# Residual stream re-tiled by column chunk, one block-transpose helper for all callers, and issue-order hints on its vector transposes

A Trainium2 kernel in Tile, reviewed for correctness before it was run.

## The reference

~~~python
import math
import jax, jax.numpy as jnp
from jax import lax
import numpy as np
D_MODEL = 2048
BATCH = 1
SEQ = 256
DEPTH = 1
MEM_LEN = 256
CONV_CH = D_MODEL // 2
CONV_WIDTH = 31
DA_HEADS = 4
DA_HEAD_DIM = 128
DA_QK = DA_HEADS * 2 * DA_HEAD_DIM
DA_WIDTH = DA_HEADS * 2 * DA_HEAD_DIM
XA_HEADS = 4
XA_HEAD_DIM = D_MODEL // 8
XA_WIDTH = XA_HEADS * XA_HEAD_DIM
N_BRANCH = 3
D_FF = 4 * D_MODEL
ROPE_THETA = 10000.0
Q_BLOCK = 128
NORM_EPS = 1e-6
IN_SIZES = (2 * CONV_CH, DA_QK, DA_QK, DA_WIDTH, XA_WIDTH, N_BRANCH * D_MODEL)
D_IN = sum(IN_SIZES)
kernel_name = "hybrid_conformer_diffattn_memxattn_gated"
def lambda_init_fn(layer_idx):
    return 0.8 - 0.6 * math.exp(-0.3 * layer_idx)
def rmsnorm(x, g):
    xf = x.astype(jnp.float32)
    y = xf * lax.rsqrt(jnp.mean(xf * xf, axis=-1, keepdims=True) + NORM_EPS)
    return (y * g.astype(jnp.float32)).astype(x.dtype)
def layernorm(x, g, b):
    xf = x.astype(jnp.float32)
    mu = jnp.mean(xf, axis=-1, keepdims=True)
    var = jnp.mean(jnp.square(xf - mu), axis=-1, keepdims=True)
    y = (xf - mu) * lax.rsqrt(var + NORM_EPS)
    return (y * g.astype(jnp.float32) + b.astype(jnp.float32)).astype(x.dtype)
def rope_tables(positions):
    inv_freq = 1.0 / (ROPE_THETA ** (jnp.arange(0, DA_HEAD_DIM, 2, dtype=jnp.float32) / DA_HEAD_DIM))
    ang = positions.astype(jnp.float32)[..., None] * inv_freq
    return jnp.cos(ang), jnp.sin(ang)
def apply_rope(t, cos, sin):
    c = cos[:, :, None, None, :].astype(t.dtype)
    s = sin[:, :, None, None, :].astype(t.dtype)
    t1, t2 = jnp.split(t, 2, axis=-1)
    return jnp.concatenate([t1 * c - t2 * s, t2 * c + t1 * s], axis=-1)
def conformer_branch(u_glu, w_dw, b_dw, g_ln, b_ln, w_out):
    a, b = jnp.split(u_glu, 2, axis=-1)
    u = a * jax.nn.sigmoid(b)
    u = lax.conv_general_dilated(
        u, w_dw[:, None, :].astype(u.dtype), window_strides=(1,),
        padding=[(CONV_WIDTH - 1, 0)],
        dimension_numbers=("NWC", "WIO", "NWC"),
        feature_group_count=CONV_CH) + b_dw
    u = jax.nn.silu(layernorm(u, g_ln, b_ln))
    return u @ w_out
def diff_attention(q, k, v, lam, lambda_init, g_subln, w_out):
    bsz, seq = q.shape[0], q.shape[1]
    scale = DA_HEAD_DIM ** -0.5
    outs = []
    for blk in range(seq // Q_BLOCK):
        q0 = blk * Q_BLOCK
        kv_len = q0 + Q_BLOCK
        qb = q[:, q0:kv_len]
        kb = k[:, :kv_len]
        vb = v[:, :kv_len]
        s = jnp.einsum("bqhmd,bkhmd->bhmqk", qb, kb).astype(jnp.float32) * scale
        mask = (q0 + jnp.arange(Q_BLOCK))[:, None] >= jnp.arange(kv_len)[None, :]
        s = jnp.where(mask, s, -jnp.inf)
        p = jax.nn.softmax(s, axis=-1)
        a = p[:, :, 0] - lam * p[:, :, 1]
        outs.append(jnp.einsum("bhqk,bkhe->bqhe", a.astype(vb.dtype), vb))
    o = jnp.concatenate(outs, axis=1)
    o = rmsnorm(o, g_subln) * (1.0 - lambda_init)
    return o.reshape(bsz, seq, DA_WIDTH) @ w_out
def memory_cross_attention(xq, mem_n, w_kv, w_out):
    bsz, seq = xq.shape[0], xq.shape[1]
    q = xq.reshape(bsz, seq, XA_HEADS, XA_HEAD_DIM)
    kv = mem_n @ w_kv
    k, v = jnp.split(kv, 2, axis=-1)
    k = k.reshape(bsz, -1, XA_HEADS, XA_HEAD_DIM)
    v = v.reshape(bsz, -1, XA_HEADS, XA_HEAD_DIM)
    s = jnp.einsum("bshd,bmhd->bhsm", q, k).astype(jnp.float32) * (XA_HEAD_DIM ** -0.5)
    p = jax.nn.softmax(s, axis=-1)
    o = jnp.einsum("bhsm,bmhd->bshd", p.astype(v.dtype), v)
    return o.reshape(bsz, seq, XA_WIDTH) @ w_out
def setup_inputs(seed: int = 0) -> dict:
    key = jax.random.key(seed)
    ks = jax.random.split(key, 32)
    f32 = jnp.float32
    def nrm(k, shape, fan_in):
        return jax.random.normal(k, shape, f32) * (fan_in ** -0.5)
    def gain(k, shape):
        return 1.0 + 0.01 * jax.random.normal(k, shape, f32)
    L = DEPTH
    return {
        "x": jax.random.normal(ks[0], (BATCH, SEQ, D_MODEL), f32),
        "mem": jax.random.normal(ks[1], (BATCH, MEM_LEN, D_MODEL), f32),
        "positions": jnp.arange(SEQ, dtype=jnp.int32)[None, :]
                     + jax.random.randint(ks[2], (BATCH, 1), 0, 1024, dtype=jnp.int32),
        "g_mix": gain(ks[3], (L, D_MODEL)),
        "w_in": nrm(ks[4], (L, D_MODEL, D_IN), D_MODEL),
        "w_dw": nrm(ks[5], (L, CONV_WIDTH, CONV_CH), CONV_WIDTH),
        "b_dw": 0.01 * jax.random.normal(ks[6], (L, CONV_CH), f32),
        "g_conv_ln": gain(ks[7], (L, CONV_CH)),
        "b_conv_ln": 0.01 * jax.random.normal(ks[8], (L, CONV_CH), f32),
        "w_conv_out": nrm(ks[9], (L, CONV_CH, D_MODEL), CONV_CH),
        "lambda_q1": 0.1 * jax.random.normal(ks[10], (L, DA_HEAD_DIM), f32),
        "lambda_k1": 0.1 * jax.random.normal(ks[11], (L, DA_HEAD_DIM), f32),
        "lambda_q2": 0.1 * jax.random.normal(ks[12], (L, DA_HEAD_DIM), f32),
        "lambda_k2": 0.1 * jax.random.normal(ks[13], (L, DA_HEAD_DIM), f32),
        "g_subln": gain(ks[14], (L, 2 * DA_HEAD_DIM)),
        "w_da_out": nrm(ks[15], (L, DA_WIDTH, D_MODEL), DA_WIDTH),
        "g_mem": gain(ks[16], (L, D_MODEL)),
        "w_mem_kv": nrm(ks[17], (L, D_MODEL, 2 * XA_WIDTH), D_MODEL),
        "w_xa_out": nrm(ks[18], (L, XA_WIDTH, D_MODEL), XA_WIDTH),
        "w_mix_out": nrm(ks[19], (L, D_MODEL, D_MODEL), D_MODEL),
        "g_mlp": gain(ks[20], (L, D_MODEL)),
        "w_up": nrm(ks[21], (L, D_MODEL, D_FF), D_MODEL),
        "w_down": nrm(ks[22], (L, D_FF, D_MODEL), D_FF),
        "g_final": gain(ks[23], (D_MODEL,)),
    }
def reference(x, mem, positions, g_mix, w_in, w_dw, b_dw, g_conv_ln, b_conv_ln, w_conv_out,
              lambda_q1, lambda_k1, lambda_q2, lambda_k2, g_subln, w_da_out,
              g_mem, w_mem_kv, w_xa_out, w_mix_out, g_mlp, w_up, w_down, g_final):
    bsz, seq = x.shape[0], x.shape[1]
    cos, sin = rope_tables(positions)
    split_idx = [int(v) for v in np.cumsum(IN_SIZES)[:-1]]
    for l in range(DEPTH):
        lambda_init = lambda_init_fn(l)
        h = rmsnorm(x, g_mix[l])
        proj = h @ w_in[l]
        u_glu, q_da, k_da, v_da, q_xa, gate_pre = jnp.split(proj, split_idx, axis=-1)
        y_conv = conformer_branch(u_glu, w_dw[l], b_dw[l], g_conv_ln[l], b_conv_ln[l], w_conv_out[l])
        q = apply_rope(q_da.reshape(bsz, seq, DA_HEADS, 2, DA_HEAD_DIM), cos, sin)
        k = apply_rope(k_da.reshape(bsz, seq, DA_HEADS, 2, DA_HEAD_DIM), cos, sin)
        v = v_da.reshape(bsz, seq, DA_HEADS, 2 * DA_HEAD_DIM)
        lam = (jnp.exp(jnp.sum(lambda_q1[l].astype(jnp.float32) * lambda_k1[l].astype(jnp.float32)))
               - jnp.exp(jnp.sum(lambda_q2[l].astype(jnp.float32) * lambda_k2[l].astype(jnp.float32)))
               + lambda_init)
        y_da = diff_attention(q, k, v, lam, lambda_init, g_subln[l], w_da_out[l])
        mem_n = rmsnorm(mem, g_mem[l])
        y_xa = memory_cross_attention(q_xa, mem_n, w_mem_kv[l], w_xa_out[l])
        gates = jax.nn.sigmoid(gate_pre).reshape(bsz, seq, N_BRANCH, D_MODEL)
        merged = gates[:, :, 0] * y_conv + gates[:, :, 1] * y_da + gates[:, :, 2] * y_xa
        x = x + merged @ w_mix_out[l]
        h2 = rmsnorm(x, g_mlp[l])
        x = x + jnp.square(jax.nn.relu(h2 @ w_up[l])) @ w_down[l]
    return rmsnorm(x, g_final)
_first_inputs = setup_inputs
def setup_inputs(seed=0):
    import zlib
    import numpy as np
    out = dict(_first_inputs(seed))
    spreads = {}
    factors = {'g_mix': 6.774,
     'b_dw': 38.006,
     'g_conv_ln': 200.0,
     'b_conv_ln': 200.0,
     'g_subln': 200.0,
     'g_mem': 59.265,
     'g_mlp': 168.595,
     'g_final': 191.256}
    for name, (base, spread) in spreads.items():
        noise = np.random.default_rng([zlib.crc32(name.encode()), seed]).standard_normal(out[name].shape)
        drawn = base * np.exp(spread * noise) if base else spread * noise
        out[name] = __import__('jax').numpy.asarray(drawn.astype(out[name].dtype))
    for name, factor in factors.items():
        out[name] = (out[name] * factor).astype(out[name].dtype)
    return out
_narrow_inputs = setup_inputs
def setup_inputs(seed=0):
    out = dict(_narrow_inputs(seed))
    wider = {'g_conv_ln': 8.7, 'b_conv_ln': 9.01, 'g_subln': 7.79, 'g_mlp': 5.58, 'g_final': 6.49}
    for name, times in wider.items():
        mean = out[name].mean()
        out[name] = (mean + times * (out[name] - mean)).astype(out[name].dtype)
    return out
_drawn_inputs = setup_inputs
def setup_inputs(seed=0):
    import zlib
    import numpy as np
    out = dict(_drawn_inputs(seed))
    spreads = {}
    factors = {}
    for name, (base, spread) in spreads.items():
        noise = np.random.default_rng([zlib.crc32(name.encode()), seed]).standard_normal(out[name].shape)
        drawn = base * np.exp(spread * noise) if base else spread * noise
        out[name] = __import__('jax').numpy.asarray(drawn.astype(out[name].dtype))
    for name, factor in factors.items():
        out[name] = (out[name] * factor).astype(out[name].dtype)
    return out
~~~

## The kernel before

This version passed the check below.

~~~python
from contextlib import ExitStack, nullcontext
import numpy as np
import concourse.bass as bass
import concourse.tile as tile
from concourse import mybir
from concourse.masks import make_identity
from concourse._compat import with_exitstack
F32 = mybir.dt.float32
F32R = mybir.dt.float32r
I32 = mybir.dt.int32
U32 = mybir.dt.uint32
AF = mybir.ActivationFunctionType
ALU = mybir.AluOpType
AX = mybir.AxisListType
PSUM = bass.MemoryType.PSUM
P = 128
D = 2048
S = 256
NT = S // P
CH = 1024
TAPS = 31
DH = 128
DFF = 8192
EPS = 1e-6
G = 512
KB = 2
CONV_RATE = 0.6
NORM_RATE = 1.0
WARM = 8
LAMBDA_INIT = 0.8 - 0.6
NEG = -3.0e38
TWO_PI = float(np.nextafter(np.float32(2 * np.pi), np.float32(0)))
def _turn_pieces(n):
    digits = "0.15915494309189533576888376337251436203445964574045644874766734405889679763"
    from fractions import Fraction
    rest = Fraction(digits)
    out = []
    for i in range(n):
        ulp = Fraction(1, 2 ** (14 + 12 * i))
        q = rest // ulp
        out.append(float(q * ulp))
        rest -= q * ulp
    return out
class Act:
    def __init__(self, pool, name, nkt):
        self.name = name
        self.nkt = nkt
        self.pool = pool
        self.hi_u = {}
        self.lo_u = {}
        self.tasks = [None] * nkt
    def _unit(self, d, part, kt):
        u = kt // 8
        if u not in d:
            d[u] = self.pool.tile([P, 8, S], F32R, tag="unit", name=f"{self.name}_{part}{u}")
        return d[u]
    def hi(self, kt, n=1):
        return self._unit(self.hi_u, "hi", kt)[:, kt % 8 : kt % 8 + n, :]
    def lo(self, kt, n=1):
        return self._unit(self.lo_u, "lo", kt)[:, kt % 8 : kt % 8 + n, :]
class Task:
    def __init__(self, gen, rate=1.0):
        self.gen = gen
        self.rate = rate
        self.credit = 0.0
        self.done = False
    def tick(self):
        self.credit += self.rate
        while self.credit > 0.999:
            self.credit -= 1.0
            self.step()
    def step(self):
        if not self.done:
            try:
                next(self.gen)
            except StopIteration:
                self.done = True
    def finish(self):
        while not self.done:
            self.step()
@with_exitstack
def decoder_layer_kernel(
    ctx: ExitStack,
    tc: tile.TileContext,
    x, mem, positions, g_mix, w_in, w_dw, b_dw, g_conv_ln, b_conv_ln, w_conv_out,
    lambda_q1, lambda_k1, lambda_q2, lambda_k2, g_subln, w_da_out,
    g_mem, w_mem_kv, w_xa_out, w_mix_out, g_mlp, w_up, w_down, g_final, inv_freq,
    out,
):
    nc = tc.nc
    x, mem, out = x[0], mem[0], out[0]
    w_in, w_conv_out, w_da_out, w_mem_kv = w_in[0], w_conv_out[0], w_da_out[0], w_mem_kv[0]
    w_xa_out, w_mix_out, w_up, w_down = w_xa_out[0], w_mix_out[0], w_up[0], w_down[0]
    const = ctx.enter_context(tc.tile_pool(name="const", bufs=1))
    units = ctx.enter_context(tc.tile_pool(name="units", bufs=13))
    wpool = ctx.enter_context(tc.tile_pool(name="wpool", bufs=3))
    work = ctx.enter_context(tc.tile_pool(name="work", bufs=2))
    psum = ctx.enter_context(tc.tile_pool(name="psum", bufs=2, space=PSUM))
    mark = [None]
    first_load = []
    lanes = {"t": [], "conv": [], "a0": [], "a1": []}
    def spawn(gen, lane="t", rate=1.0):
        t = Task(gen, rate)
        lanes[lane].append(t)
        return t
    def prune():
        for lane in lanes.values():
            lane[:] = [t for t in lane if not t.done]
    def side_step():
        for lane in lanes.values():
            if lane:
                lane[0].tick()
        prune()
    def later(ins, first):
        tc.add_manual_dep(
            ins.ins, first.ins.name,
            mybir.DependencyInfo(mybir.DependencyClass.NoSync, mybir.DependencyReason.DATA),
            reason="issue order",
        )
    def finish(*tasks):
        for t in tasks:
            if t is not None:
                t.finish()
    ident = const.tile([P, P], F32, name="ident")
    neg_half = const.tile([P, 8], F32, name="neg_half")
    ones = const.tile([P, P], F32, name="ones")
    with tc.high_priority():
        nc.vector.memset(neg_half, -0.5)
        nc.vector.memset(ones, 1.0 / CH)
        make_identity(nc, ident)
        pw = psum.tile([P, P], F32, tag="at", name="pw")
        for _ in range(WARM):
            nc.tensor.matmul(pw, ones, ones, start=True, stop=True)
        warm = const.tile([P, 1], F32, name="warm")
        nc.scalar.activation(warm, neg_half[:, 0:1], AF.Square)
    def transpose(dst, src):
        k = src.shape[0]
        nc.tensor.transpose(dst, src, ident[:k, :k])
    vecs = (("g_mix", g_mix), ("g_mem", g_mem), ("g_mlp", g_mlp), ("b_dw", b_dw),
            ("g_ln", g_conv_ln), ("b_ln", b_conv_ln), ("g_sub", g_subln))
    col = {}
    n_vec = 0
    for nm, ap in vecs:
        col[nm] = n_vec
        n_vec += ap.shape[1] // P
    vec = const.tile([P, n_vec], F32, name="vec")
    rows_a = const.tile([16, P], F32, name="rows_a")
    rows_b = const.tile([n_vec - 16, P], F32, name="rows_b")
    nc.scalar.dma_start(rows_a, g_mix.rearrange("o (c p) -> (o c) p", p=P))
    def columns(rows, c0):
        n = rows.shape[0]
        pv = psum.tile([P, 512], F32, tag="at", name="pv")
        transpose(pv[:, :n], rows)
        nc.vector.tensor_copy(vec[:, c0 : c0 + n], pv[:, :n])
    def vcol(nm, i):
        return vec[:, col[nm] + i : col[nm] + i + 1]
    def rsqrt_of(ss, n, dim, name):
        m = const.tile([P, n], F32, name=name + "_m")
        nc.vector.tensor_scalar(m, ss, 1.0 / dim, EPS, ALU.mult, ALU.add)
        rv = const.tile([P, n], F32, name=name)
        nc.gpsimd.tensor_tensor(rv, m, neg_half[:, :n], op=ALU.pow)
        return rv
    def both(f):
        seen = []
        def g(t, ps):
            seen.append(ps)
            if len(seen) == NT:
                f(seen)
        return g
    def by_tok(a):
        return [a[:, t, :] for t in range(NT)]
    def to_parts(src, dst, kt0, nkt, gname=None):
        for b in range(0, nkt, 2):
            ps = psum.tile([P, 2, S], F32, tag="tr", name="tr")
            for c in range(2):
                for t in range(NT):
                    transpose(ps[:, c, t * P : (t + 1) * P], src[t][:, (b + c) * P : (b + c + 1) * P])
            yield
            k = kt0 + b
            if gname is None:
                nc.scalar.copy(dst.hi(k, 2), ps)
                nc.vector.tensor_tensor(dst.lo(k, 2), ps, dst.hi(k, 2).bitcast(F32), op=ALU.subtract)
            else:
                for c in range(2):
                    g = vcol(gname, k + c)
                    nc.scalar.activation(dst.hi(k + c), ps[:, c : c + 1, :], AF.Copy, scale=g)
                for c in range(2):
                    g = vcol(gname, k + c)
                    nc.vector.scalar_tensor_tensor(
                        dst.lo(k + c), ps[:, c : c + 1, :], g, dst.hi(k + c).bitcast(F32), ALU.mult, ALU.subtract
                    )
            yield
    def block_transpose(src, dst):
        B = 32
        for q in range(P // B):
            for c in range(P // B):
                for t in range(NT):
                    nc.vector.transpose(
                        dst[c * B : (c + 1) * B, :, t * P + q * B : t * P + (q + 1) * B],
                        src[t].rearrange("p (j c k) -> p j c k", c=P // B, k=B)[q * B : (q + 1) * B, :, c, :],
                    )
            yield
    def block_transpose2(src, dst):
        B = 32
        out_v = dst.rearrange("p j (t s) -> p t j s", t=NT)
        in_v = src.rearrange("p t (j c k) -> p t j c k", c=P // B, k=B)
        for q in range(P // B):
            for c in range(P // B):
                nc.vector.transpose(
                    out_v[c * B : (c + 1) * B, :, :, q * B : (q + 1) * B], in_v[q * B : (q + 1) * B, :, :, c, :]
                )
            yield
    def to_parts_dve(src, dst, kt0, gname=None):
        st = work.tile([P, G // P, S], F32, tag="chunk", name="st", bufs=4)
        yield from (block_transpose if isinstance(src, list) else block_transpose2)(src, st)
        for b in range(0, G // P, 2):
            k = kt0 + b
            if gname is None:
                nc.scalar.copy(dst.hi(k, 2), st[:, b : b + 2, :])
                nc.vector.tensor_tensor(dst.lo(k, 2), st[:, b : b + 2, :], dst.hi(k, 2).bitcast(F32), op=ALU.subtract)
            else:
                for c in range(2):
                    nc.scalar.activation(
                        dst.hi(k + c), st[:, b + c : b + c + 1, :], AF.Copy, scale=vcol(gname, k + c)
                    )
                for c in range(2):
                    nc.vector.scalar_tensor_tensor(
                        dst.lo(k + c), st[:, b + c : b + c + 1, :], vcol(gname, k + c),
                        dst.hi(k + c).bitcast(F32), ALU.mult, ALU.subtract,
                    )
            yield
    def transpose_plain(src, dst, kt0, nkt):
        for b in range(0, nkt, 2):
            ps = psum.tile([P, 2, S], F32, tag="tr", name="tr")
            for c in range(2):
                for t in range(NT):
                    transpose(ps[:, c, t * P : (t + 1) * P], src[t][:, (b + c) * P : (b + c + 1) * P])
            yield
            nc.scalar.copy(dst[:, kt0 + b : kt0 + b + 2, :], ps)
            yield
    def group(w, r0, c0, act, evac, prep=None, split=0):
        nkt = act.nkt
        nkb = nkt // KB
        ps = [psum.tile([P, G], F32, tag="acc", name=f"acc{t}", bufs=4) for t in range(NT)]
        def products(t, kt, whi, wlo):
            hi, lo = act.hi(kt)[:, 0, :], act.lo(kt)[:, 0, :]
            tt = slice(t * P, (t + 1) * P)
            c = kt % KB
            nc.tensor.matmul(ps[t], hi[:, tt], whi[:, c, :], start=kt == 0, stop=False)
            nc.tensor.matmul(ps[t], hi[:, tt], wlo[:, c, :], start=False, stop=False)
            return nc.tensor.matmul(ps[t], lo[:, tt], whi[:, c, :], start=False, stop=kt == nkt - 1)
        held = []
        for kb in range(nkb):
            k = kb * KB
            if prep is not None:
                prep(k)
            raw = wpool.tile([P, KB, G], F32, tag="raw", name="raw", bufs=5)
            ld = nc.sync.dma_start(
                raw, w[r0 + k * P : r0 + (k + KB) * P, c0 : c0 + G].rearrange("(c p) n -> p c n", p=P)
            )
            if prep is not None and kb < 2:
                later(ld, first_load[kb])
            whi = wpool.tile([P, KB, G], F32R, tag="whi", name="whi", bufs=4)
            wlo = wpool.tile([P, KB, G], F32R, tag="wlo", name="wlo")
            with tc.high_priority():
                nc.scalar.copy(whi, raw)
                nc.vector.tensor_tensor(wlo, raw, whi.bitcast(F32), op=ALU.subtract)
            if kb >= nkb - split:
                held.append((k, whi, wlo))
                continue
            for c in range(KB):
                finish(act.tasks[k + c])
                for t in range(NT):
                    mark[0] = products(t, k + c, whi, wlo)
            side_step()
        for k, _, _ in held:
            finish(*act.tasks[k : k + KB])
        mm = None
        for t in range(NT):
            with tc.issue_after(mm.ins) if mm is not None else nullcontext():
                for k, whi, wlo in held:
                    for c in range(KB):
                        mm = products(t, k + c, whi, wlo)
            evac(t, ps[t])
    def chunk_squares(xin, ssum, c):
        junk = work.tile([P, G], F32, tag="t2k", name="junk", bufs=4)
        for t in range(NT):
            nc.scalar.activation(junk, xin[:, t, :], AF.Square, accum_out=ssum[:, t, c : c + 1])
        yield
    def load_chunk(src, c, cuts):
        xin = work.tile([P, NT, G], F32, tag="chunk", name="xin", bufs=4)
        n = G // cuts
        for i in range(cuts):
            cols = slice(c * G + i * n, c * G + (i + 1) * n)
            first_load.append(
                nc.sync.dma_start(xin[:, :, i * n : (i + 1) * n], src[:, cols].rearrange("(t p) n -> p t n", p=P))
            )
        return xin
    def sum_rsqrt(ssum, dim, name):
        tot = const.tile([P, NT], F32, name=name + "_t")
        nc.vector.tensor_reduce(tot, ssum, AX.X, ALU.add)
        return rsqrt_of(tot, NT, dim, name)
    xT = Act(units, "xT", 16)
    ss_x = const.tile([P, NT, 4], F32, name="ss_x")
    rinv = {}
    x_parts = {}
    x_squares = []
    def x_prep(k):
        c = k // 4
        if k % 4 == 0:
            xin = load_chunk(x, c, 2 if c == 0 else 1)
            if c == 0:
                columns(rows_a, 0)
            x_parts[c] = Task(to_parts(by_tok(xin), xT, c * 4, 4, "g_mix"))
            x_squares.append(spawn(chunk_squares(xin, ss_x, c)))
        for _ in range(2):
            x_parts[c].step()
    cosT = const.tile([P, NT, DH // 2], F32, name="cosT")
    sinT = const.tile([P, NT, DH // 2], F32, name="sinT")
    taps = const.tile([P, TAPS * 8], F32, name="taps")
    lam = const.tile([P, 1], F32, name="lam")
    gsub = const.tile([P, 2], F32, name="gsub")
    def load_vectors():
        for nm, ap in vecs[1:]:
            r = col[nm] - 16
            nc.sync.dma_start(rows_b[r : r + ap.shape[1] // P, :], ap.rearrange("o (c p) -> (o c) p", p=P))
            yield
        yield
        columns(rows_b, 16)
        yield
    def load_taps():
        pw = psum.tile([P, 512], F32, tag="at", name="pw")
        for h in range(2):
            transpose(pw[:, h * 124 : (h + 1) * 124], dwr[:, h, :])
        nc.vector.tensor_copy(taps, pw[:, : TAPS * 8])
        yield
    def tables():
        nc.vector.tensor_tensor(prod, lams[:, 0:2, :], lams[:, 2:4, :], op=ALU.mult)
        dots = work.tile([P, 2], F32, name="dots", bufs=1)
        nc.vector.tensor_reduce(dots, prod, AX.X, ALU.add)
        ex = work.tile([P, 2], F32, name="ex", bufs=1)
        nc.scalar.activation(ex, dots, AF.Exp)
        yield
        nc.vector.tensor_scalar(lam, ex[:, 0:1], ex[:, 1:2], LAMBDA_INIT, ALU.subtract, ALU.add)
        nc.vector.tensor_scalar_mul(gsub, vec[:, col["g_sub"] : col["g_sub"] + 2], 1.0 - LAMBDA_INIT)
        yield
        H2 = DH // 2
        posf = work.tile([P, NT], F32, name="posf", bufs=1)
        nc.vector.tensor_copy(posf, pos_i)
        tmp = work.tile([P, 8, NT, H2], F32, tag="chunk", name="tmp", bufs=4)
        ang, ah, al, turn = (tmp[:, i] for i in range(4))
        frs = [tmp[:, 4], tmp[:, 5]]
        wholes = [tmp[:, 6].bitcast(I32), tmp[:, 7].bitcast(I32)]
        turns = 0
        for t in range(NT):
            nc.vector.tensor_scalar_mul(ang[:, t, :], invf, posf[:, t : t + 1])
        yield
        nc.vector.tensor_scalar(
            ah.bitcast(U32), ang.bitcast(U32), 0xFFFFF000, None, ALU.bitwise_and
        )
        nc.vector.tensor_tensor(al, ang, ah, op=ALU.subtract)
        yield
        first = True
        for part, n in ((al, 4), (ah, 5)):
            for cst in reversed(_turn_pieces(n)):
                whole, fr = wholes[turns % 2], frs[turns % 2]
                turns += 1
                nc.vector.tensor_scalar(whole, part, cst, None, ALU.mult)
                if first:
                    nc.vector.scalar_tensor_tensor(turn, part, cst, whole, ALU.mult, ALU.subtract)
                    first = False
                else:
                    nc.vector.scalar_tensor_tensor(fr, part, cst, whole, ALU.mult, ALU.subtract)
                    nc.vector.tensor_tensor(turn, turn, fr, op=ALU.add)
                yield
        for dst, shift in ((sinT, 0.0), (cosT, 0.25)):
            whole, fr = wholes[turns % 2], frs[turns % 2]
            turns += 1
            nc.vector.tensor_scalar(whole, turn, shift, None, ALU.add)
            nc.vector.scalar_tensor_tensor(fr, turn, shift, whole, ALU.add, ALU.subtract)
            nc.scalar.activation(dst, fr, AF.Sin, scale=TWO_PI)
            yield
    uT = units.tile([P, 8, S], F32, tag="unit", name="uT")
    conv = units.tile([P, 8, S], F32, tag="unit", name="conv")
    cvT = Act(units, "cvT", 8)
    sig = {}
    def evac_b(g):
        def f(ps):
            sig[g] = work.tile([P, NT, G], F32, tag="chunk", bufs=4, name="sig")
            if g == 0:
                finish(*x_squares)
                rinv["x"] = sum_rsqrt(ss_x, D, "rinv_x")
            for t in range(NT):
                nc.scalar.activation(sig[g][:, t, :], ps[t], AF.Sigmoid, scale=rinv["x"][:, t : t + 1])
        return both(f)
    conv_tasks = []
    def conv_half(g):
        u = sig[g]
        yield from transpose_plain(by_tok(u), uT, g * 4, 4)
        cbs = range(g * 4, g * 4 + 4)
        for d in range(TAPS):
            for cb in cbs:
                i = (TAPS - 1 - d) * 8 + cb
                w = taps[:, i : i + 1]
                if d == 0:
                    ins = nc.vector.tensor_scalar(
                        conv[:, cb, :], uT[:, cb, :], w, vcol("b_dw", cb), ALU.mult, ALU.add
                    )
                else:
                    ins = nc.vector.scalar_tensor_tensor(
                        conv[:, cb, d:], uT[:, cb, : S - d], w, conv[:, cb, d:], ALU.mult, ALU.add
                    )
                later(ins, mark[0])
            yield
    def conv_norm():
        finish(*conv_tasks)
        lnt = work.tile([P, 4, S], F32, tag="chunk", name="lnt", bufs=4)
        var, std, rstd, nwt = (lnt[:, i, :] for i in range(4))
        pm = psum.tile([P, S], F32, tag="tr", name="pm")
        for h in range(2):
            hs = slice(h * P, (h + 1) * P)
            nc.vector.tensor_reduce(nwt[:, hs], conv[:, :, hs].rearrange("p c s -> p s c"), AX.X, ALU.add)
            yield
        nc.tensor.matmul(pm, ones, nwt, start=True, stop=True)
        yield
        for cb in range(8):
            nc.vector.tensor_tensor(conv[:, cb, :], conv[:, cb, :], pm, op=ALU.subtract)
            if cb % 4 == 3:
                yield
        for cb in range(8):
            sq = work.tile([P, S], F32, tag="ln", name="sq", bufs=4)
            nc.scalar.activation(sq, conv[:, cb, :], AF.Square)
            if cb == 0:
                first = sq
            else:
                nc.vector.tensor_tensor(nwt, first if cb == 1 else nwt, sq, op=ALU.add)
            if cb % 2:
                yield
        pvar = psum.tile([P, S], F32, tag="tr", name="pvar")
        nc.tensor.matmul(pvar, ones, nwt, start=True, stop=True)
        yield
        nc.vector.tensor_scalar(var, pvar, EPS, None, ALU.add)
        nc.scalar.activation(std, var, AF.Sqrt)
        yield
        nc.vector.reciprocal(rstd, std)
        yield
        nc.vector.tensor_tensor(nwt, rstd, rstd, op=ALU.mult)
        nc.vector.tensor_tensor(nwt, nwt, var, op=ALU.mult)
        nc.vector.tensor_scalar(nwt, nwt, -0.5, 1.5, ALU.mult, ALU.add)
        nc.vector.tensor_tensor(rstd, rstd, nwt, op=ALU.mult)
        yield
        for cb in range(8):
            nc.vector.tensor_tensor(conv[:, cb, :], conv[:, cb, :], rstd, op=ALU.mult)
            if cb % 4 == 3:
                yield
        for cb in range(8):
            g, b = vcol("g_ln", cb), vcol("b_ln", cb)
            sg = work.tile([P, S], F32, tag="ln", name="sg", bufs=4)
            nc.scalar.activation(sg, conv[:, cb, :], AF.Sigmoid, scale=g, bias=b)
            y = work.tile([P, S], F32, tag="ln", name="y", bufs=4)
            nc.scalar.activation(y, conv[:, cb, :], AF.Identity, scale=g, bias=b)
            yield
            nc.vector.tensor_tensor(y, y, sg, op=ALU.mult)
            nc.scalar.copy(cvT.hi(cb)[:, 0, :], y)
            nc.vector.tensor_tensor(cvT.lo(cb)[:, 0, :], y, cvT.hi(cb)[:, 0, :].bitcast(F32), op=ALU.subtract)
            yield
    def evac_a(g):
        def f(ps):
            for t in range(NT):
                nc.vector.scalar_tensor_tensor(
                    sig[g][:, t, :], ps[t], rinv["x"][:, t : t + 1], sig[g][:, t, :], ALU.mult, ALU.mult
                )
            if g == 0:
                finish(t_vec, t_taps)
            conv_tasks.append(spawn(conv_half(g), "conv", CONV_RATE))
        return both(f)
    memT = Act(units, "memT", 16)
    ss_mem = const.tile([P, NT, 4], F32, name="ss_mem")
    def load_mem(c):
        xin = load_chunk(mem, c, 1)
        yield
        yield from to_parts(by_tok(xin), memT, c * 4, 4, "g_mem")
        yield from chunk_squares(xin, ss_mem, c)
        if c == 3:
            rinv["mem"] = sum_rsqrt(ss_mem, D, "rinv_mem")
        yield
    group(w_in, 0, CH, xT, evac_b(0), prep=x_prep)
    invf = const.tile([P, DH // 2], F32, name="invf")
    later(nc.gpsimd.dma_start(invf, inv_freq.partition_broadcast(P)), mark[0])
    pos_i = const.tile([P, NT], I32, name="pos_i")
    later(nc.gpsimd.dma_start(pos_i, positions.rearrange("o (t p) -> p (o t)", p=P)), mark[0])
    scr = work.tile([P, 8, P], F32, tag="chunk", name="scr", bufs=4)
    dwr, lams, prod = scr[:124, 0:2, :], scr[:, 2:6, :], scr[:, 6:8, :]
    later(
        nc.gpsimd.dma_start(dwr, w_dw[0].rearrange("t (c p) -> (t c) p", p=P).rearrange("(h q) p -> q h p", h=2)), mark[0]
    )
    for i, ap in enumerate((lambda_q1, lambda_q2, lambda_k1, lambda_k2)):
        later(nc.gpsimd.dma_start(lams[:, i, :], ap[0].partition_broadcast(P)), mark[0])
    t_vec = spawn(load_vectors())
    t_taps = spawn(load_taps())
    group(w_in, 0, 0, xT, evac_a(0))
    t_mem = [spawn(load_mem(c)) for c in range(4)]
    memT.tasks = [t_mem[kt // 4] for kt in range(16)]
    group(w_in, 0, CH + G, xT, evac_b(1))
    group(w_in, 0, G, xT, evac_a(1))
    t_norm = spawn(conv_norm(), "conv", NORM_RATE)
    cvT.tasks = [t_norm] * 8
    kxT = units.tile([P, 8, S], F32, tag="unit", name="kxT")
    vx = units.tile([P, NT, CH], F32, tag="unit", name="vx")
    def evac_kx(g):
        def f(ps):
            if g == 0:
                finish(*t_mem)
            kx = work.tile([P, NT, G], F32, tag="chunk", bufs=4, name="kx")
            for t in range(NT):
                nc.scalar.activation(kx[:, t, :], ps[t], AF.Copy, scale=rinv["mem"][:, t : t + 1])
            kx_tasks.append(spawn(block_transpose2(kx, kxT[:, g * 4 : g * 4 + 4, :])))
        return both(f)
    def evac_vx(g):
        def f(ps):
            for t in range(NT):
                nc.scalar.activation(vx[:, t, g * G : (g + 1) * G], ps[t], AF.Copy, scale=rinv["mem"][:, t : t + 1])
        return both(f)
    kx_tasks = []
    t_tables = spawn(tables())
    for g in range(2):
        group(w_mem_kv, 0, g * G, memT, evac_kx(g))
    for g in range(2):
        group(w_mem_kv, 0, CH + g * G, memT, evac_vx(g))
    xqT = units.tile([P, 8, S], F32, tag="unit", name="xqT")
    xq_tasks = []
    def evac_xq(g):
        def f(ps):
            xq = work.tile([P, NT, G], F32, tag="chunk", bufs=4, name="xq")
            for t in range(NT):
                nc.scalar.activation(xq[:, t, :], ps[t], AF.Copy, scale=rinv["x"][:, t : t + 1])
            xq_tasks.append(spawn(block_transpose2(xq, xqT[:, g * 4 : g * 4 + 4, :])))
        return both(f)
    for g in range(2):
        group(w_in, 0, 5120 + g * G, xT, evac_xq(g))
    xaT = Act(units, "xaT", 8)
    def cross_head(h):
        ps = psum.tile([P, NT, S], F32, tag="at", name="xs")
        for t in range(NT):
            for db in range(2):
                nc.tensor.matmul(
                    ps[:, t, :], xqT[:, 2 * h + db, t * P : (t + 1) * P], kxT[:, 2 * h + db, :],
                    start=db == 0, stop=db == 1,
                )
        yield
        nm = work.tile([P, NT], F32, tag="nm", name="xnm")
        nc.vector.tensor_reduce(nm, ps, AX.X, ALU.max)
        nc.vector.tensor_scalar_mul(nm, nm, -1.0 / 16)
        yield
        p = work.tile([P, NT, S], F32, tag="t2k", name="xp", bufs=4)
        z = work.tile([P, NT], F32, tag="z", name="xz")
        for t in range(NT):
            nc.scalar.activation(
                p[:, t, :], ps[:, t, :], AF.Exp, bias=nm[:, t : t + 1], scale=1.0 / 16, accum_out=z[:, t : t + 1]
            )
        yield
        rz = work.tile([P, NT], F32, tag="rz", name="xrz")
        nc.vector.reciprocal(rz, z)
        for t in range(NT):
            nc.scalar.activation(p[:, t, :], p[:, t, :], AF.Copy, scale=rz[:, t : t + 1])
        yield
        pt = psum.tile([P, 2, S], F32, tag="at", name="xpt")
        for mb in range(2):
            for t in range(NT):
                transpose(pt[:, mb, t * P : (t + 1) * P], p[:, t, mb * P : (mb + 1) * P])
        yield
        pT = work.tile([P, 2, S], F32, tag="t2k", name="xpT", bufs=4)
        nc.scalar.copy(pT, pt)
        yield
        po = psum.tile([P, 2, S], F32, tag="at", name="xo")
        for db in range(2):
            for mb in range(2):
                c0 = h * 256 + db * P
                nc.tensor.matmul(po[:, db, :], vx[:, mb, c0 : c0 + P], pT[:, mb, :], start=mb == 0, stop=mb == 1)
        yield
        nc.scalar.copy(xaT.hi(2 * h, 2), po)
        nc.vector.tensor_tensor(xaT.lo(2 * h, 2), po, xaT.hi(2 * h, 2).bitcast(F32), op=ALU.subtract)
        yield
    def cross():
        finish(*kx_tasks, *xq_tasks)
        for h in range(4):
            yield from cross_head(h)
    t_cross = spawn(cross(), "a0")
    xaT.tasks = [t_cross] * 8
    qT = units.tile([P, 8, S], F32, tag="unit", name="qT")
    kT = units.tile([P, 8, S], F32, tag="unit", name="kT")
    vda = units.tile([P, NT, CH], F32, tag="unit", name="vda")
    qk_tasks = []
    def evac_rope(dst, g):
        def f(ps):
            finish(t_tables)
            H2 = DH // 2
            rot = work.tile([P, NT, G], F32, tag="chunk", bufs=4, name="rot")
            for t in range(NT):
                sc = rinv["x"][:, t : t + 1]
                cs = cosT[:, t, :].unsqueeze(1).to_broadcast([P, 8, H2])
                sn = sinT[:, t, :].unsqueeze(1).to_broadcast([P, 8, H2])
                pv8 = ps[t].rearrange("p (a d) -> p a d", d=H2)
                ac = work.tile([P, 8, H2], F32, tag="t2k", name="ropec", bufs=4)
                as_ = work.tile([P, 8, H2], F32, tag="t2k", name="ropes", bufs=4)
                nc.vector.scalar_tensor_tensor(ac, pv8, sc, cs, ALU.mult, ALU.mult)
                nc.vector.scalar_tensor_tensor(as_, pv8, sc, sn, ALU.mult, ALU.mult)
                c2 = ac.rearrange("p (m h) d -> p m h d", h=2)
                s2 = as_.rearrange("p (m h) d -> p m h d", h=2)
                o2 = rot[:, t, :].rearrange("p (m h d) -> p m h d", h=2, d=H2)
                nc.vector.tensor_tensor(o2[:, :, 0, :], c2[:, :, 0, :], s2[:, :, 1, :], op=ALU.subtract)
                nc.vector.tensor_tensor(o2[:, :, 1, :], c2[:, :, 1, :], s2[:, :, 0, :], op=ALU.add)
            qk_tasks.append(spawn(transpose_plain(by_tok(rot), dst, g * 4, 4)))
        return both(f)
    def evac_v(g):
        def f(ps):
            for t in range(NT):
                nc.scalar.activation(vda[:, t, g * G : (g + 1) * G], ps[t], AF.Copy, scale=rinv["x"][:, t : t + 1])
        return both(f)
    for g in range(2):
        group(w_in, 0, 2048 + g * G, xT, evac_rope(qT, g))
    for g in range(2):
        group(w_in, 0, 3072 + g * G, xT, evac_rope(kT, g))
    ready_v = []
    daT = Act(units, "daT", 8)
    def diff_head(h):
        s_sb = []
        sall = work.tile([P, 768], F32, name="score", bufs=2)
        for t in range(NT):
            nk = (t + 1) * P
            ps = psum.tile([P, 2, S], F32, tag="at", name="ds")
            for m in range(2):
                nc.tensor.matmul(
                    ps[:, m, :nk], qT[:, 2 * h + m, t * P : (t + 1) * P], kT[:, 2 * h + m, :nk],
                    start=True, stop=True,
                )
            sc = sall[:, 256 * t : 256 * t + 2 * nk].rearrange("p (m k) -> p m k", m=2)
            nc.scalar.activation(sc, ps[:, :, :nk], AF.Copy, scale=float(DH) ** -0.5)
            nc.gpsimd.affine_select(
                sc[:, :, t * P : nk], sc[:, :, t * P : nk], pattern=[[0, 2], [-1, P]],
                compare_op=ALU.is_ge, fill=NEG, base=0, channel_multiplier=1,
            )
            s_sb.append(sc)
            yield
        nms, zs = [], []
        for t in range(NT):
            nm = work.tile([P, 2], F32, tag="nm", name="dnm")
            nc.vector.tensor_reduce(nm, s_sb[t], AX.X, ALU.max, negate=True)
            nms.append(nm)
        yield
        for t in range(NT):
            z = work.tile([P, 2], F32, tag="z", name="dz")
            for m in range(2):
                nc.scalar.activation(
                    s_sb[t][:, m, :], s_sb[t][:, m, :], AF.Exp, bias=nms[t][:, m : m + 1], accum_out=z[:, m : m + 1]
                )
            zs.append(z)
        yield
        for t in range(NT):
            rz = work.tile([P, 2], F32, tag="rz", name="drz")
            nc.vector.reciprocal(rz, zs[t])
            zs[t] = rz
        for t in range(NT):
            nc.vector.tensor_scalar(
                s_sb[t][:, 1, :], s_sb[t][:, 1, :], zs[t][:, 1:2], lam, ALU.mult, ALU.mult
            )
        for t in range(NT):
            nc.vector.scalar_tensor_tensor(
                s_sb[t][:, 0, :], s_sb[t][:, 0, :], zs[t][:, 0:1], s_sb[t][:, 1, :], ALU.mult, ALU.subtract
            )
        yield
        while not ready_v:
            yield
        blocks = [(0, 0), (1, 0), (1, 1)]
        pt = psum.tile([P, 3, P], F32, tag="at", name="dpt")
        for i, (t, kb) in enumerate(blocks):
            transpose(pt[:, i, :], s_sb[t][:, 0, kb * P : (kb + 1) * P])
        yield
        aT = work.tile([P, 3, P], F32, tag="t2k", name="aT", bufs=4)
        nc.scalar.copy(aT, pt)
        yield
        po = psum.tile([P, NT, S], F32, tag="at", name="do")
        for i, (t, kb) in enumerate(blocks):
            nc.tensor.matmul(
                po[:, t, :], aT[:, i, :], vda[:, kb, h * 256 : (h + 1) * 256], start=kb == 0, stop=kb == t
            )
        yield
        ss = work.tile([P, NT], F32, tag="oss", name="oss")
        o = work.tile([P, NT, S], F32, tag="t2k", name="o", bufs=4)
        for t in range(NT):
            nc.scalar.activation(o[:, t, :], po[:, t, :], AF.Square, accum_out=ss[:, t : t + 1])
        ms = work.tile([P, NT], F32, tag="oms", name="oms")
        nc.vector.tensor_scalar(ms, ss, 1.0 / 256, EPS, ALU.mult, ALU.add)
        ro = work.tile([P, NT], F32, tag="oro", name="oro")
        nc.gpsimd.tensor_tensor(ro, ms, neg_half[:, :NT], op=ALU.pow)
        yield
        for t in range(NT):
            nc.scalar.activation(o[:, t, :], po[:, t, :], AF.Copy, scale=ro[:, t : t + 1])
        yield
        pt2 = psum.tile([P, 2, S], F32, tag="at", name="dot")
        for eb in range(2):
            for t in range(NT):
                transpose(pt2[:, eb, t * P : (t + 1) * P], o[:, t, eb * P : (eb + 1) * P])
        yield
        for eb in range(2):
            kt = 2 * h + eb
            nc.scalar.activation(daT.hi(kt)[:, 0, :], pt2[:, eb, :], AF.Copy, scale=gsub[:, eb : eb + 1])
        for eb in range(2):
            kt = 2 * h + eb
            nc.vector.scalar_tensor_tensor(
                daT.lo(kt)[:, 0, :], pt2[:, eb, :], gsub[:, eb : eb + 1], daT.hi(kt)[:, 0, :].bitcast(F32),
                ALU.mult, ALU.subtract,
            )
        yield
    def diff(h):
        finish(*qk_tasks)
        yield from diff_head(h)
    t_diff = [spawn(diff(h), f"a{h % 2}") for h in range(4)]
    daT.tasks = [t_diff[kt // 2] for kt in range(8)]
    for g in range(2):
        group(w_in, 0, 4096 + g * G, xT, evac_v(g))
    ready_v.append(True)
    gates = {}
    def gate_group(i, c):
        def f(ps):
            gates[i, c] = work.tile([P, NT, G], F32, tag="gate", name="gate", bufs=4)
            for t in range(NT):
                nc.scalar.activation(gates[i, c][:, t, :], ps[t], AF.Sigmoid, scale=rinv["x"][:, t : t + 1])
        group(w_in, 0, 6144 + i * D + c * G, xT, both(f))
    mT = Act(units, "mT", 16)
    NC4 = D // G
    def products(c):
        mg = work.tile([P, NT, G], F32, tag="chunk", bufs=4, name="mg")
        for j, (i, w, act) in enumerate(((2, w_xa_out, xaT), (1, w_da_out, daT), (0, w_conv_out, cvT))):
            def f(ps, i=i, j=j):
                for t in range(NT):
                    gt = gates[i, c][:, t, :]
                    if j == 0:
                        nc.vector.tensor_tensor(mg[:, t, :], ps[t], gt, op=ALU.mult)
                    else:
                        nc.vector.tensor_tensor(gt, ps[t], gt, op=ALU.mult)
                for t in range(NT):
                    gt = gates[i, c][:, t, :]
                    if j > 0:
                        nc.vector.tensor_tensor(mg[:, t, :], mg[:, t, :], gt, op=ALU.add)
            group(w, 0, c * G, act, both(f))
        tk = spawn(to_parts_dve(mg, mT, c * 4))
        mT.tasks[c * 4 : c * 4 + 4] = [tk] * 4
    for c in range(NC4):
        for i in range(3):
            gate_group(i, c)
        products(c)
    x1 = [units.tile([P, D], F32, tag="unit", name=f"x1_{t}") for t in range(NT)]
    for t in range(NT):
        later(nc.gpsimd.dma_start(x1[t], x[t * P : (t + 1) * P, :]), mark[0])
    gfin = units.tile([P, D], F32, tag="unit", name="gfin")
    later(nc.gpsimd.dma_start(gfin, g_final.partition_broadcast(P)), mark[0])
    x1T = Act(units, "x1T", 16)
    ss1 = const.tile([P, NT, 4], F32, name="ss1")
    def squares(src, dst, c):
        for t in range(NT):
            junk = work.tile([P, G], F32, tag="t2k", name="junk", bufs=4)
            nc.scalar.activation(junk, src[t][:, c * G : (c + 1) * G], AF.Square, accum_out=dst[:, t, c : c + 1])
    def x1_task(c):
        yield from to_parts_dve([x1[t][:, c * G : (c + 1) * G] for t in range(NT)], x1T, c * 4, "g_mlp")
        squares(x1, ss1, c)
        if c == NC4 - 1:
            rinv["mlp"] = sum_rsqrt(ss1, D, "rinv_mlp")
        yield
    for c in range(NC4):
        def f(ps, c=c):
            for t in range(NT):
                xs = x1[t][:, c * G : (c + 1) * G]
                nc.vector.tensor_tensor(xs, ps[t], xs, op=ALU.add)
            tk = spawn(x1_task(c))
            x1T.tasks[c * 4 : c * 4 + 4] = [tk] * 4
        group(w_mix_out, 0, c * G, mT, both(f))
    ss2 = const.tile([P, NT, 8], F32, name="ss2")
    def final_scale(t):
        tot = const.tile([P, 1], F32, name=f"tot{t}")
        nc.vector.tensor_reduce(tot, ss2[:, t, :], AX.X, ALU.add)
        rv = rsqrt_of(tot, 1, D, f"rinv_fin{t}")
        for c in range(NC4):
            xs = x1[t][:, c * G : (c + 1) * G]
            if c == NC4 - 1:
                nc.vector.scalar_tensor_tensor(xs, xs, rv, gfin[:, c * G : (c + 1) * G], ALU.mult, ALU.mult)
            elif c % 2 == 1:
                nc.scalar.activation(xs, xs, AF.Copy, scale=rv)
            else:
                nc.vector.tensor_scalar_mul(xs, xs, rv)
            nc.sync.dma_start(out[t * P : (t + 1) * P, c * G : (c + 1) * G], xs)
    for j in range(DFF // D):
        uu = Act(units, f"ff{j}", 16)
        for g in range(4):
            def f(ps, g=g, uu=uu):
                ru = work.tile([P, NT, G], F32, tag="chunk", bufs=4, name="ru")
                for t in range(NT):
                    nc.scalar.activation(ru[:, t, :], ps[t], AF.Relu, scale=rinv["mlp"][:, t : t + 1])
                for t in range(NT):
                    nc.scalar.activation(ru[:, t, :], ru[:, t, :], AF.Square)
                tk = spawn(to_parts_dve(ru, uu, g * 4))
                uu.tasks[g * 4 : g * 4 + 4] = [tk] * 4
            group(w_up, 0, j * D + g * G, x1T, both(f))
        for c in range(NC4):
            last = j == DFF // D - 1
            H = G // 2
            def f(t, ps, c=c, last=last):
                xs = x1[t][:, c * G : (c + 1) * G]
                if not last:
                    nc.vector.tensor_tensor(xs, ps, xs, op=ALU.add)
                    return
                for h in range(2):
                    hs = slice(h * H, (h + 1) * H)
                    nc.vector.tensor_tensor(xs[:, hs], ps[:, hs], xs[:, hs], op=ALU.add)
                for h in range(2):
                    hs = slice(h * H, (h + 1) * H)
                    junk = work.tile([P, H], F32, tag="t2k", name="junk", bufs=4)
                    i = 2 * c + h
                    nc.scalar.activation(junk, xs[:, hs], AF.Square, accum_out=ss2[:, t, i : i + 1])
                if c == NC4 - 1:
                    final_scale(t)
                else:
                    nc.vector.tensor_tensor(xs, xs, gfin[:, c * G : (c + 1) * G], op=ALU.mult)
            group(w_down, j * D, c * G, uu, f, split=3 if last and c == NC4 - 1 else 0)
_INS = ["x", "mem", "positions", "g_mix", "w_in", "w_dw", "b_dw", "g_conv_ln", "b_conv_ln", "w_conv_out",
        "lambda_q1", "lambda_k1", "lambda_q2", "lambda_k2", "g_subln", "w_da_out",
        "g_mem", "w_mem_kv", "w_xa_out", "w_mix_out", "g_mlp", "w_up", "w_down", "g_final"]
_OUT = (1, S, D)
def kernel(**inputs):
    import concourse.bacc as _bacc
    from concourse.bass_utils import run_bass_kernel_spmd as _run
    nc = _bacc.Bacc("TRN2", target_bir_lowering=False, num_devices=1)
    arrays, args = {}, []
    values = {n: np.ascontiguousarray(inputs[n]) for n in _INS}
    e = np.arange(0, DH, 2) / DH
    values["inv_freq"] = np.float32(1) / (10000.0 ** e).astype(np.float32)
    for name, a in values.items():
        arrays[f"in_{name}_dram"] = a
        args.append(nc.dram_tensor(f"in_{name}_dram", a.shape, mybir.dt.from_np(a.dtype), kind="ExternalInput").ap())
    args.append(nc.dram_tensor("out_0_dram", _OUT, F32, kind="ExternalOutput").ap())
    with tile.TileContext(nc, schedule_with_timeline_sim=True) as tc:
        decoder_layer_kernel(tc, *args)
    r = _run(nc, [arrays], core_ids=[0])
    return r.results[0]["out_0_dram"]
~~~

## The change

The residual `x1` is stored by column chunk as `[P, NT, G]` views of two unit tiles, the layout that `mg` and `ru` already have. One `block_transpose2` can then serve every caller: each vector transpose covers both token tiles, which halves the instruction count for the `x1` chunks. Each vector transpose also gets a NoSync edge to the latest matmul in `mark[0]`, so the scheduler does not pull transposes ahead of the work that feeds the PE. The arithmetic is meant to stay the same.

~~~diff
--- before.py
+++ after.py
@@ -189,31 +189,22 @@
                     nc.vector.scalar_tensor_tensor(
                         dst.lo(k + c), ps[:, c : c + 1, :], g, dst.hi(k + c).bitcast(F32), ALU.mult, ALU.subtract
                     )
             yield
-    def block_transpose(src, dst):
-        B = 32
-        for q in range(P // B):
-            for c in range(P // B):
-                for t in range(NT):
-                    nc.vector.transpose(
-                        dst[c * B : (c + 1) * B, :, t * P + q * B : t * P + (q + 1) * B],
-                        src[t].rearrange("p (j c k) -> p j c k", c=P // B, k=B)[q * B : (q + 1) * B, :, c, :],
-                    )
-            yield
     def block_transpose2(src, dst):
         B = 32
         out_v = dst.rearrange("p j (t s) -> p t j s", t=NT)
         in_v = src.rearrange("p t (j c k) -> p t j c k", c=P // B, k=B)
         for q in range(P // B):
             for c in range(P // B):
-                nc.vector.transpose(
+                ins = nc.vector.transpose(
                     out_v[c * B : (c + 1) * B, :, :, q * B : (q + 1) * B], in_v[q * B : (q + 1) * B, :, :, c, :]
                 )
+                later(ins, mark[0])
             yield
     def to_parts_dve(src, dst, kt0, gname=None):
         st = work.tile([P, G // P, S], F32, tag="chunk", name="st", bufs=4)
-        yield from (block_transpose if isinstance(src, list) else block_transpose2)(src, st)
+        yield from block_transpose2(src, st)
         for b in range(0, G // P, 2):
             k = kt0 + b
             if gname is None:
                 nc.scalar.copy(dst.hi(k, 2), st[:, b : b + 2, :])
@@ -749,29 +740,30 @@
     for c in range(NC4):
         for i in range(3):
             gate_group(i, c)
         products(c)
-    x1 = [units.tile([P, D], F32, tag="unit", name=f"x1_{t}") for t in range(NT)]
-    for t in range(NT):
-        later(nc.gpsimd.dma_start(x1[t], x[t * P : (t + 1) * P, :]), mark[0])
+    x1u = [units.tile([P, 2, NT, G], F32, tag="unit", name=f"x1_{u}") for u in range(NC4 // 2)]
+    x1c = [x1u[c // 2][:, c % 2] for c in range(NC4)]
+    for c in range(NC4):
+        later(
+            nc.gpsimd.dma_start(x1c[c], x[:, c * G : (c + 1) * G].rearrange("(t p) n -> p t n", p=P)), mark[0]
+        )
     gfin = units.tile([P, D], F32, tag="unit", name="gfin")
     later(nc.gpsimd.dma_start(gfin, g_final.partition_broadcast(P)), mark[0])
     x1T = Act(units, "x1T", 16)
     ss1 = const.tile([P, NT, 4], F32, name="ss1")
-    def squares(src, dst, c):
+    def x1_task(c):
+        yield from to_parts_dve(x1c[c], x1T, c * 4, "g_mlp")
         for t in range(NT):
             junk = work.tile([P, G], F32, tag="t2k", name="junk", bufs=4)
-            nc.scalar.activation(junk, src[t][:, c * G : (c + 1) * G], AF.Square, accum_out=dst[:, t, c : c + 1])
-    def x1_task(c):
-        yield from to_parts_dve([x1[t][:, c * G : (c + 1) * G] for t in range(NT)], x1T, c * 4, "g_mlp")
-        squares(x1, ss1, c)
+            nc.scalar.activation(junk, x1c[c][:, t, :], AF.Square, accum_out=ss1[:, t, c : c + 1])
         if c == NC4 - 1:
             rinv["mlp"] = sum_rsqrt(ss1, D, "rinv_mlp")
         yield
     for c in range(NC4):
         def f(ps, c=c):
             for t in range(NT):
-                xs = x1[t][:, c * G : (c + 1) * G]
+                xs = x1c[c][:, t, :]
                 nc.vector.tensor_tensor(xs, ps[t], xs, op=ALU.add)
             tk = spawn(x1_task(c))
             x1T.tasks[c * 4 : c * 4 + 4] = [tk] * 4
         group(w_mix_out, 0, c * G, mT, both(f))
@@ -780,9 +772,9 @@
         tot = const.tile([P, 1], F32, name=f"tot{t}")
         nc.vector.tensor_reduce(tot, ss2[:, t, :], AX.X, ALU.add)
         rv = rsqrt_of(tot, 1, D, f"rinv_fin{t}")
         for c in range(NC4):
-            xs = x1[t][:, c * G : (c + 1) * G]
+            xs = x1c[c][:, t, :]
             if c == NC4 - 1:
                 nc.vector.scalar_tensor_tensor(xs, xs, rv, gfin[:, c * G : (c + 1) * G], ALU.mult, ALU.mult)
             elif c % 2 == 1:
                 nc.scalar.activation(xs, xs, AF.Copy, scale=rv)
@@ -804,9 +796,9 @@
         for c in range(NC4):
             last = j == DFF // D - 1
             H = G // 2
             def f(t, ps, c=c, last=last):
-                xs = x1[t][:, c * G : (c + 1) * G]
+                xs = x1c[c][:, t, :]
                 if not last:
                     nc.vector.tensor_tensor(xs, ps, xs, op=ALU.add)
                     return
                 for h in range(2):
~~~

## The check

The check is the build for the chip, then a run in the instruction-level simulator with its race detector on. The run must end, and the outputs must be finite and agree with the reference within bounds. The ways it can end:

A. it passes
B. a data race: two accesses to the same memory (SBUF, PSUM or DRAM) that nothing orders, a PSUM bank conflict among them
C. a semaphore race: a wait that different increments can meet, or an increment or clear that is not ordered with a wait and can change what the wait sees
D. deadlock or hang: instructions wait on each other for ever, whether the build finds the cycle, the simulator stops, or the run times out
E. NaN or inf turns up in an output or on the way
F. wrong values: finite, but they differ from the reference by more than the check allows
G. a read of memory that was never written or still holds another tile's data, or an access out of bounds
H. the build refuses the kernel: no space, an operand or instruction that the hardware rules do not allow, or a check of the builder such as low-precision accumulation
I. the chip stops the program with an error

## The review, before the run

**Scheduling edges, the largest risk.** `later(ins, mark[0])` now runs for every transpose of `kx`, `xq`, `mg`, `x1c` and `ru`.
- `mark[0]` always names a matmul already traced, because `group` sets it at `mark[0] = products(...)`. It is never None here: the first group has run before any `block_transpose2` task is spawned.
- A cycle would need that matmul to wait, through a slot, on something traced after it that leads back to the transpose.
- Tag `chunk` has 4 slots. The worst point is after `evac_kx(1)`: `sig[1]`, `kx0`, `tmp` and `kx1`, exactly 4. `scr` is finished by then, since its last reader is the first step of `tables`. The next chunk is `xq0`, traced after both `kx` tasks have drained.
- In the MLP, one `ru` and one `st` are live. A task needs 7 steps and a group of 16 k-tiles gives 8.
- The `nm` tag (2 slots) may be shared by two difference heads in phase. Its waits lead only to an Exp, never to a block transpose, so the new edges close no cycle.
- - The yield count per block transpose is unchanged at four, so the trace interleaving stays as it was.

**Handle returned by the transpose.** `later` needs `ins.ins`. `conv_half` already uses the same call with other vector instructions. `nc.vector.transpose` is the one method whose return value was not used before, so it deserves the least trust. A method that returned nothing would stop the build.

**Unit slots.** `[P, 2, NT, G]` is 2·2·512·4 = 8 KiB, the same as `[P, 8, S]`. Two tiles replace two tiles. At the first write the live set is `mT` (4); then `x1u` (2), `gfin` (1) and `x1T` (4) make 11 of 13. In the MLP, `x1u`, `gfin`, `x1T` and `uu` are again 11, and the next `uu` reuses slots as before.

**Loads of x1c.** There are four DMAs, two per unit tile, into disjoint halves. The source view `"(t p) n -> p t n"` is the one `load_chunk` uses, and the destination has the same shape `[128, 2, 512]`. All are issued from gpsimd. Several gpsimd DMAs into pieces of one recycled tile already occur with `scr`. Every column 0 to 2047 is written before `tensor_tensor(xs, ps[t], xs)` reads it, and Tile orders that read behind the DMA.

**Transpose indexing.** `in_v` has strides t 512, j 128, c 32, k 1. The slice is `[32, 2, 4, 32]`, and `out_v` gives `[32, 2, 4, 32]` with t 128 and j 256. Element (token t·128+q·32+s, column j·128+c·32+k) lands at partition c·32+k, block j, position t·128+q·32+s. That equals the removed `block_transpose`. `mg` already used these free-dimension strides; only the row pitch differs.

**Consumers of x1.** All were converted: the mix-out evacuation, `x1_task`, the down-projection evacuation and `final_scale`. Each uses `x1c[c][:, t, :]`, shape `[P, 512]`. No reference to `x1[t]` or `squares` remains. `xs[:, hs]` and the output DMA keep their shapes. `gfin` is still `[P, D]`, sliced by column.

**rinv["mlp"].** The last `x1_task` is finished by `finish(act.tasks[k + c])` at kb = 6 of the first `w_up` group, before that group's evacuation reads it. All of `ss1` is written by then: tasks 0 to 2 finish before task 3.

**In-place updates.** The squares and the transposes read `x1c` before `w_down` adds into it. These are Tile-tracked read-then-write pairs. In `final_scale`, chunks 0 to 2 were already multiplied by `gfin` and chunk 3 is multiplied there, as before.

**PSUM and semaphores.** No bank, accumulation flag or explicit semaphore changes. Each vector transpose has one SBUF input, so the hazard of two inputs in different quadrants does not apply.

**Numerics.** The splits, sums and accumulation order are unchanged.

Chances: A 93%, B 1%, C 0.5%, D 2%, E 0.3%, F 1%, G 0.7%, H 1.3%, I 0.2%.

Forecast: A.

## The result

The version passed the check.

## An earlier try

An earlier version of this change deadlocked:

~~~text
DeadlockException: Deadlock detected!
Tile daT_lo0_3557 (needed by I-3558, InstTensorScalarPtr from kernel.py::701) is waiting for a slot of tag 'unit' of pool 'units' (bufs=11); all of that tag's slots are held by conv_101, daT_hi0_3554, kT_2060, qT_2059, vda_2061, xT_hi0_116, xT_hi1_236, xT_lo0_119, xT_lo1_239, xaT_hi0_2270, xaT_lo0_2272.
Tile ds_3609 (needed by I-3610, InstMatmult from kernel.py::624) is waiting for a slot of tag 'at' of pool 'psum' (bufs=2); all of that tag's slots are held by dot_3522, dot_3527.
Tile y_4200 (needed by I-4201, InstActivation from kernel.py::452) is waiting for a slot of tag 'ln' of pool 'work' (bufs=4); all of that tag's slots are held by sg_4198, y_4059, y_4110, y_4153.
Tile whi_4253 (needed by I-4255, InstTensorCopy from kernel.py::257) is waiting for a slot of tag 'whi' (without tag= or offset=, a tile's tag is its name) of pool 'wpool' (bufs=4); all of that tag's slots are held by whi_4161, whi_4182, whi_4204, whi_4225.
[cut]
~~~

From that version to this one:

~~~diff
--- before.py
+++ after.py
@@ -92,7 +92,7 @@
     w_in, w_conv_out, w_da_out, w_mem_kv = w_in[0], w_conv_out[0], w_da_out[0], w_mem_kv[0]
     w_xa_out, w_mix_out, w_up, w_down = w_xa_out[0], w_mix_out[0], w_up[0], w_down[0]
     const = ctx.enter_context(tc.tile_pool(name="const", bufs=1))
-    units = ctx.enter_context(tc.tile_pool(name="units", bufs=11))
+    units = ctx.enter_context(tc.tile_pool(name="units", bufs=13))
     wpool = ctx.enter_context(tc.tile_pool(name="wpool", bufs=3))
     work = ctx.enter_context(tc.tile_pool(name="work", bufs=2))
     psum = ctx.enter_context(tc.tile_pool(name="psum", bufs=2, space=PSUM))
@@ -741,7 +741,8 @@
         for i in range(3):
             gate_group(i, c)
         products(c)
-    x1c = [work.tile([P, NT, G], F32, name=f"x1_{c}", bufs=1) for c in range(NC4)]
+    x1u = [units.tile([P, 2, NT, G], F32, tag="unit", name=f"x1_{u}") for u in range(NC4 // 2)]
+    x1c = [x1u[c // 2][:, c % 2] for c in range(NC4)]
     for c in range(NC4):
         later(
             nc.gpsimd.dma_start(x1c[c], x[:, c * G : (c + 1) * G].rearrange("(t p) n -> p t n", p=P)), mark[0]
~~~

## Which parts matter

Each of these was run through the same check:

- the change without its part at lines 193 to 202 (from `def block_transpose(src, dst):`) of the kernel before: passed the check

## Why

**The unit pool decides it.** The earlier try put the four residual chunks into pool `work` as untagged tiles with `bufs=1`, and cut `units` from 13 to 11. The bytes balance: two units of 8 KiB against four chunks of 4 KiB. Slots, however, are shared only within a tag, and the pool was full long before the residual exists.

The 11 holders named are four `xT` units, `conv`, `qT`, `kT`, `vda`, two `xaT` units and `daT_hi0`. The tile `daT_lo0` is the twelfth.

**How the earlier try closed its circle.**
- In code order, all 11 holders are first written before `daT_lo0`, whose writer is I-3558. Their last readers come later, so `daT_lo0` waits for readers behind it.
- The last readers of `conv` are the `sg` and `y` activations in `conv_norm`. The tile `y_4200` waits for a slot of tag `ln`, held by three older `y` tiles and `sg_4198`.
- A `y` is released only after it is copied to `cvT.hi` and subtracted into `cvT.lo`. No `cvT` unit is among the holders, so no `y` had been released, and `y_4059`, `y_4110`, `y_4153` belong to `cb` 0, 1 and 2.
- `cvT_hi0` is first written after `y_4059`, hence after `daT_lo0`. First writes of one tag keep code order, so it queues behind `daT_lo0`, which needs a holder such as `conv` to be released.
- `qT` and `kT` wait for score matmuls of later heads. Their `ds_3609` needs an `at` slot, held by two `dot` tiles that are still to be evacuated into `daT`.

**Why 13 holds.** `daT_lo0` takes slot 12. The `dot` tiles can then be emptied, later heads can run their scores, and `qT` and `kT` can be released. `cvT_hi0` takes slot 13. `cvT_lo0` would be a fourteenth while everything else is live, so it may depend on such a release. These steps are inferred from the code and the report; the run shows only that 13 slots succeed.

A second tight place is the merge. From the task of `products(2)` on, `xT` (4), `xaT`, `daT`, `cvT` (2 each) and `mT` (4) make 14. The last of them must wait until `xT_hi0` is released in `gate_group(2, 3)`, which does not depend on `mT`. The change leaves both peaks alone, because `x1u` is two `unit` tiles where `x1` was two.

**The residual's data.** Each unit tile receives two DMAs into disjoint halves `x1u[c // 2][:, c % 2]`, four in all. They cover every column before `nc.vector.tensor_tensor(xs, ps[t], xs, op=ALU.add)` reads it, and Tile orders that read behind the DMA.

In `block_transpose2` the element at token t·128+q·32+s and column j·128+c·32+k goes to partition c·32+k, block j, position t·128+q·32+s. The removed helper wrote it to the same place. With the `t` and `j` dimensions of `out_v` exchanged, its shape would no longer match that of `in_v`: either the build refuses it or tokens land under the wrong columns (not run).

**The new order edges.** `later(ins, mark[0])` points from each transpose to a matmul already traced. Every such edge runs forward in code, so only a slot wait could close a cycle through it.

**What the evidence does not settle.**
- The run with the old `block_transpose` kept passed, but nothing calls that function after the change, so it says little more.
- Dropping only the edges was not run.
- 12 `unit` slots, or `x1` in `work` with 13 units, were not run.
- The deadlock report is cut, so the role of the stalled `whi` tiles stays open.

## On a chip

A simulator pass leaves open whether the transposes, now twice as long for the residual, and the order edges help or harm the time on a chip; nothing shown measures it. The rule on two SBUF inputs in different quadrants in the Trainium skill's page "VectorE: DVE Perf Modes" does not apply to a transpose, which has one input. This rests on that page and on the code; no chip run is shown.

## The review in hindsight

The forecast was right. The step that decided it is "Two tiles replace two tiles", with 13 slots unchanged: the earlier try moved both tiles out of the pool, cut two slots with them, and deadlocked.

There is one real gap. The slot section counts only from the residual onward: "make 11 of 13". That suggests two spare slots, but it is not the peak of the pool. In the difference attention, `xT`, `conv`, `qT`, `kT`, `vda`, `xaT` and `daT` already need 12, and `cvT` asks for two more, which makes 14 unless `qT` and `kT` are released first. In the merge, `xT`, `xaT`, `daT`, `cvT` and `mT` ask for 14 while `xT` is still read by `gate_group`.

The forecast survives because the change touches neither peak. The same count would have judged a pool of 11 as just large enough, and the earlier try shows that it is not. Listing every `tag="unit"` tile and every `Act` with its last reader would have shown the peak.

The doubt about the return value of `nc.vector.transpose` was fair to raise, and the run closed it.

## What to carry to other kernels

When tiles move between pools at equal bytes, count the slots of each tag over the whole kernel and not only where the moved tiles live: the earlier try deadlocked in attention, long before the residual is loaded. For each tag, list the tiles with their first writer and last reader in code order, and find the place where the demand comes closest to `bufs` or exceeds it. Where it exceeds it, check that some holder's last reader can run without the waiting tile and without any tile of that tag first written after it, since those queue behind it.
